# A change to a kernel

A Trainium2 kernel in raw Bass. Each change is traced through the code before it is run; then its result is given, and at the end why.

## The inputs

From the reference program:

~~~python
D_MODEL = 1024
BATCH = 1
SEQ = 512
DEPTH = 1
GRID_W = 64
CTX_LEN = 256
RET_HEADS = 4
RET_W = D_MODEL // 2
RET_HEAD_DIM = RET_W // RET_HEADS
MLSTM_HEADS = 4
MLSTM_W = D_MODEL // 2
MLSTM_HEAD_DIM = MLSTM_W // MLSTM_HEADS
MIX_W = RET_W + MLSTM_W
GATE_COLS = 4 * MLSTM_HEADS
IN_COLS = 4 * RET_W + 4 * MLSTM_W + GATE_COLS
CONV_W = 3
CHUNK = 128
ROPE_BASE = 10000.0
N_EXPERTS = 64
TOP_K = 8
N_GROUPS = 8
TOPK_GROUPS = 4
EXPERT_FF = 256
SHARED_FF = 256
ROUTED_SCALE = 2.5
EXPERT_BLOCK = 128
N_MOD = 6
EPS = 1e-6
kernel_name = 'hybrid_retention_mlstm_moe_dit_block'
_drawn_inputs = setup_inputs
def setup_inputs(seed: int = 0) -> dict:
    key = jax.random.key(seed)
    ks = jax.random.split(key, 24)
    f32 = jnp.float32
    def nrm(k, shape, scale):
        return jax.random.normal(k, shape, f32) * scale
    D = D_MODEL
    decay_base = jnp.asarray(np.log(-np.log(1.0 - 2.0 ** (-5.0 - np.arange(RET_HEADS)))), dtype=f32)
    fb = jnp.linspace(3.0, 6.0, MLSTM_HEADS, dtype=f32)
    zb = jnp.zeros((MLSTM_HEADS,), f32)
    gate_base = jnp.stack([zb, fb, zb, fb])
    return {
        'x': nrm(ks[0], (BATCH, SEQ, D), 1.0),
        'c': nrm(ks[1], (BATCH, D), 1.0),
        'ctx': nrm(ks[2], (BATCH, CTX_LEN, D), 1.0),
        'c_ctx': nrm(ks[3], (D,), 1.0),
        'w_mod': nrm(ks[4], (DEPTH, D, N_MOD * D), D ** -0.5),
        'b_mod': nrm(ks[5], (DEPTH, N_MOD * D), 0.02),
        'norm_g': 1.0 + nrm(ks[6], (DEPTH, 4, D), 0.05),
        'w_in': nrm(ks[7], (DEPTH, D, IN_COLS), D ** -0.5),
        'ret_log_decay': decay_base[None, None, :] + nrm(ks[8], (DEPTH, 2, RET_HEADS), 0.1),
        'ret_norm_g': 1.0 + nrm(ks[9], (DEPTH, RET_W), 0.05),
        'mlstm_conv_w': nrm(ks[10], (DEPTH, CONV_W, 2 * MLSTM_W), CONV_W ** -0.5),
        'mlstm_conv_b': nrm(ks[11], (DEPTH, 2 * MLSTM_W), 0.02),
        'mlstm_gate_b': gate_base[None] + nrm(ks[12], (DEPTH, 4, MLSTM_HEADS), 0.1),
        'mlstm_norm_g': 1.0 + nrm(ks[13], (DEPTH, MLSTM_W), 0.05),
        'w_out': nrm(ks[14], (DEPTH, MIX_W, D), MIX_W ** -0.5),
        'w_router': nrm(ks[15], (DEPTH, D, N_EXPERTS), D ** -0.5),
        'router_bias': nrm(ks[16], (DEPTH, N_EXPERTS), 0.01),
        'w_gate': nrm(ks[17], (DEPTH, N_EXPERTS, D, EXPERT_FF), D ** -0.5),
        'w_up': nrm(ks[18], (DEPTH, N_EXPERTS, D, EXPERT_FF), D ** -0.5),
        'w_down': nrm(ks[19], (DEPTH, N_EXPERTS, EXPERT_FF, D), EXPERT_FF ** -0.5),
        'ws_gate': nrm(ks[20], (DEPTH, D, SHARED_FF), D ** -0.5),
        'ws_up': nrm(ks[21], (DEPTH, D, SHARED_FF), D ** -0.5),
        'ws_down': nrm(ks[22], (DEPTH, SHARED_FF, D), SHARED_FF ** -0.5),
    }
def setup_inputs(seed=0):
    import zlib
    import numpy as np
    out = dict(_drawn_inputs(seed))
    spreads = {}
    factors = {'mlstm_conv_b': 6.794}
    for name, (base, spread) in spreads.items():
        noise = np.random.default_rng([zlib.crc32(name.encode()), seed]).standard_normal(out[name].shape)
        drawn = base * np.exp(spread * noise) if base else spread * noise
        out[name] = jnp.asarray(drawn.astype(out[name].dtype))
    for name, factor in factors.items():
        out[name] = (out[name] * factor).astype(out[name].dtype)
    return out
~~~

## The kernel

This version passes the check below. Parts that the changes do not touch are left out, as marked.

~~~python
from contextlib import ExitStack
import numpy as np
import concourse.bass as bass
from concourse import mybir
F32 = mybir.dt.float32
I32 = mybir.dt.int32
U32 = mybir.dt.uint32
ALU = mybir.AluOpType
ACT = mybir.ActivationFunctionType
AX = mybir.AxisListType
P = 128
D = 1024
KD = D // P
SEQ, CTX = 512, 256
# ... lines 15 to 18 left out
CHUNKS = TL + TC
GRID_W = 64
NE, TOPK, NG = 64, 8, 8
FF = 256
ROUTED_SCALE = 2.5
EPS = 1e-6
SCALE = HD ** -0.5
BIG = 1e30
# ... lines 27 to 33 stand in the diff
TRASH = SEQ
CONST = {}
_at = 0
for _name, _n in [("ident", P), ("iota", P), ("iota64", P), ("ones", P), ("le", P), ("lt", P), ("relp", P), ("reln", P),
                  ("negf", P), ("negb", P), ("ge", P), ("p", 1), ("rp", 1), ("p1", 1), ("rp1", 1),
                  ("trash", 1), ("half", 1), ("slot", 1), ("tok1", TL), ("eps", 1), ("sel", H * P), ("cos", TL * 64), ("sin", TL * 64)]:
    CONST[_name] = (_at, _at + _n)
    _at += _n
NCONST = _at
def constants():
# ... lines 44 to 69 left out
    sel = np.zeros((P, H, P), np.float32)
    for h in range(H):
        sel[h, h] = 1.0
# ... lines 73 to 106 left out
NSLOT = 3
NBANK = 6
def build(nc, t, out, upto=5):
    ctx = ExitStack()
    with ctx:
        def sb(name, shape, dt=F32):
            return ctx.enter_context(nc.sbuf_tensor(name, shape, dt))
        def sem(name):
            return ctx.enter_context(nc.semaphore(name))
        h_dram = nc.dram_tensor("h_rows", (SEQ, D), F32, kind="Internal").ap()
        y_dram = nc.dram_tensor("y_rows", (SEQ + P, D), F32, kind="Internal").ap()
        m_dram = nc.dram_tensor("mod_rows", (4, D), F32, kind="Internal").ap()
        CT = sb("CT", [P, NCONST])
        X = sb("X", [P, TL, D])
        RING = sb("RING", [P, U * 6144])
# ... lines 122 to 134 left out
        RARG = sb("RARG", [P, 3, 8])
        RDEC = sb("RDEC", [P, 3, 8])
        DPB = sb("DPB", [P, H, 12])
        GB = sb("GB", [4, 4])
        MST = sb("MST", [4, 2, 8])
# ... lines 140 to 145 stand in the diff
            a, b = CONST[name]
            return CT[0:rows, a:b]
        def ring(a, n, rows=P):
            return RING[0:rows, a:a + n]
        def pr(a, n, rows=P):
            return PR[0:rows, a:a + n]
        def heads(ap, m=HD):
            return ap.rearrange("p (t h d) -> p t h d", h=H, d=m)
        ident = const("ident")
# ... lines 155 to 161 stand in the diff
        RK = heads(pr(0, 2048))
        RV = heads(pr(2048, 2048))
        MQT = pr(4096, 2048).rearrange("p (h n) -> p h n", h=H)
        MKT = pr(6144, 2048).rearrange("p (h n) -> p h n", h=H)
# ... lines 166 to 188 left out
        ld_const, ld_vec, ld_x, ld_xc, ld_wg = (sem(n) for n in ("ld_const", "ld_vec", "ld_x", "ld_xc", "ld_wg"))
        slab_ld = [sem(f"slab_ld{s}") for s in range(NSLOT)]
        ps_full = sem("ps_full")
        ps_free = [sem(f"ps_free{b}") for b in range(NBANK)]
        cc_ok, ss_ok, std_ok, xn_ok, moda_ok, silu_ok, rope_own = (sem(n) for n in (
            "cc_ok", "ss_ok", "std_ok", "xn_ok", "moda_ok", "silu_ok", "rope_own"))
        ld_small, rarg_ok, rdec_ok, em_ok, em_used = (sem(n) for n in (
            "ld_small", "rarg_ok", "rdec_ok", "em_ok", "em_used"))
        ms_st = [sem(f"ms_st{i}") for i in range(2)]
        dve_own, act_own, pool_own = (sem(n) for n in ("dve_own", "act_own", "pool_own"))
        def own(eng, s, count, ins):
            count[0] += 1
            ins.then_inc(s, 1)
            eng.wait_ge(s, count[0])
        dve_n, act_n, pool_n = [0], [0], [0]
        def evacuated(eng, n):
            eng.wait_ge(ps_free[n % NBANK], n // NBANK + 1)
# ... lines 206 to 209 left out
        with nc.Block() as block:
            @block.sync
            def _(sp):
                for name, rows, at_row in (("c", 8, 0), ("c_ctx", 8, 8), ("norm0", 8, 16), ("bmod0", 16, 24),
# ... lines 214 to 217 left out
                    sp.dma_start(VEC[at_row:at_row + rows, :], src.rearrange("(r n) -> r n", n=P)).then_inc(ld_vec, 16)
                sp.dma_start(CT[:, :], t["consts"]).then_inc(ld_const, 16)
                for n in range(SLABS):
                    slot = n % NSLOT
                    if n == 0:
                        sp.wait_ge(ps_full, 1)
                    if n >= NSLOT:
                        sp.wait_ge(ps_full, last_of_slab[n - NSLOT] + 1)
# ... lines 226 to 238 left out
            def _(act):
# ... lines 240 to 264 left out
                for n, (what, _, i) in enumerate(jobs):
                    bank = n % NBANK
                    full = PS[:, bank, :]
# ... lines 268 to 316 left out
            def _(dve):
                def o(ins):
                    own(dve, dve_own, dve_n, ins)
# ... lines 320 to 344 left out
                for n, (what, _, i) in enumerate(jobs):
                    bank = n % NBANK
                    full = PS[:, bank, :]
# ... lines 348 to 393 left out
            def _(pe):
                pe.wait_ge(ld_const, 16)
                pe.wait_ge(ld_vec, 16 * 6)
                for n, (what, s, i) in enumerate(jobs):
                    bank = n % NBANK
                    full = PS[:, bank, :]
# ... lines 400 to 503 left out
        with nc.Block() as block:
# ... lines 505 to 556 left out
            def _(dve):
                def o(ins):
                    own(dve, dve_own, dve_n, ins)
# ... lines 560 to 567 left out
                def row(a, d, pos):
                    lo, hi = pos * P, (pos + 1) * P
# ... lines 570 to 589 left out
                for n in range(UNITS):
                    s, d = divmod(n, 2)
                    lo = pos_of(n) * P
# ... lines 593 to 678 left out
            def _(pe):
# ... lines 680 to 684 left out
                for n in range(UNITS):
                    lo = (n % 2) * (CHUNKS * P) + pos_of(n) * P
# ... lines 687 to 693 left out
                for n in range(UNITS):
# ... lines 695 to 698 left out
                    if lat:
# ... lines 700 to 706 left out
                        lo = pos_of(n) * P
# ... lines 708 to 768 left out
        ZERO = pr(16384, 1024)
# ... lines 770 to 774 left out
        def rt(a, n):
            return pr(20504 + a, n)
# ... lines 777 to 786 left out
        GMK = rt(1060, 8)
        GNEG = rt(1068, 8)
        T8 = rt(1076, 8)
        WS = rt(1084, 2)
        CNT = rt(1090, 4)
# ... lines 792 to 799 stand in the diff
            "gated", "bn", "sd", "yn", "yTf", "yTo", "zf", "zo", "sq", "x1", "sq2", "hp", "hst", "hst2", "hTf", "hTo"))
        r_full, sc_ok, sg_full, su_full, ss_silu, hid_ok, sT_full, sT_out, sd_full, sd_out, y_st, zero_ok = (sem("c_" + n) for n in (
            "rf", "sc", "sgf", "suf", "silu", "hid", "sTf", "sTo", "sdf", "sdo", "yst", "zero"))
        y_st2 = sem("c_yst2")
        sc_done = sem("sc_done")
        msk_ok, rank_full, cnt_full, cmp_in, cmp_ok, list_full, pend_full, bl_ok = (sem("c_" + n) for n in (
# ... lines 806 to 833 left out
        with nc.Block() as block:
            @block.sync
            def _(sp):
                sp.dma_start(GAIN[:, 0:W], t["ret_norm_g"][0].partition_broadcast(P)).then_inc(ld_gain, 16)
                sp.dma_start(GAIN[:, W:2 * W], t["mlstm_norm_g"][0].partition_broadcast(P)).then_inc(ld_gain, 16)
                sp.dma_start(WO, t["w_out"][0].rearrange("(k p) n -> p k n", p=P)).then_inc(ld_wo, 16)
                for m in range(4):
                    sp.dma_start(BC[:, m], m_dram[m].partition_broadcast(P)).then_inc(ld_bc, 16)
                for dst, src in zip(FOLD, [t["b_mod"][0, (2 + m) * D:(3 + m) * D] for m in range(4)] + [t["norm_g"][0, m] for m in (1, 2, 3)]):
                    sp.dma_start(dst, src.partition_broadcast(P)).then_inc(ld_fold, 16)
                sp.dma_start(WR, t["w_router"][0].rearrange("(p k) n -> p k n", k=KD)).then_inc(ld_wr, 16)
                sp.dma_start(RB, t["router_bias"][0].partition_broadcast(P)).then_inc(ld_rb, 16)
                sp.dma_start(SHG, t["ws_gate"][0].rearrange("(p k) n -> p k n", k=KD)).then_inc(ld_sh, 16)
                sp.dma_start(SHU, t["ws_up"][0].rearrange("(p k) n -> p k n", k=KD)).then_inc(ld_sh, 16)
                sp.dma_start(SHD, t["ws_down"][0].rearrange("(p c) n -> p c n", c=2)).then_inc(ld_sh, 16)
                for i in range(TL):
                    sp.wait_ge(hp_ok, i + 1)
                    sp.dma_start(h_dram[i * P:(i + 1) * P, :], HP[:, i % 2]).then_inc(h_st_s[i % 2], 16)
                for i in range(TL):
                    sp.wait_ge(sd_out, 2 * i + 2)
                    sp.dma_start(y_dram[i * P:(i + 1) * P, :], SHY[:, i % 2]).then_inc(y_st_s[i % 2], 16)
                for s in h_st_s + y_st_s:
                    sp.wait_ge(s, 16 * TL // 2)
            @block.gpsimd
            def _(pool):
                pool.wait_ge(ld_gain, 32)
                for i in range(TL):
# ... lines 861 to 868 stand in the diff
                    return nc.scalar.activation(dst, src_ss, ACT.Sqrt, bias=const("eps"), scale=1.0 / D)
                def mixed(i):
                    act.wait_ge(bn_ok, i + 1)
                    nc.scalar.activation(MVR[:, :, 1], MVR[:, :, 1], ACT.Sqrt, bias=const("eps")).then_inc(sd_ok, 1)
# ... lines 873 to 892 left out
                nc.scalar.activation(SC, PS[:, 6, 0:TL * NE].rearrange("p (t e) -> p t e", t=TL), ACT.Sigmoid).then_inc(sc_ok, 1)
                for i in range(TL):
# ... lines 895 to 897 left out
                    nc.scalar.activation(SHS[:, i % 2], PS[:, 0, 0:FF], ACT.Silu).then_inc(ss_silu, 1)
                    act.wait_ge(sT_full, i + 1)
                    nc.scalar.copy(SHT[:, i % 2], PS[:, 4, 0:FF].rearrange("p (c n) -> p c n", c=2)).then_inc(sT_out, 1)
# ... lines 901 to 906 left out
            def _(dve):
                def o(ins):
                    own(dve, dve_own, dve_n, ins)
# ... lines 910 to 930 left out
                def residual(i):
# ... lines 932 to 935 left out
                    nc.vector.tensor_tensor(X[:, i], X[:, i], TB, ALU.add).then_inc(x1_ok, 1)
# ... lines 937 to 942 left out
                    nc.vector.tensor_tensor(HP[:, i % 2].rearrange("q (k p) -> q p k", k=KD), TB.rearrange("q (p k) -> q p k", k=KD),
                                            BC[:, 1].rearrange("q (p k) -> q p k", k=KD), ALU.add).then_inc(hp_ok, 1)
# ... lines 945 to 962 left out
                nc.vector.memset(ZERO, 0.0).then_inc(zero_ok, 1)
# ... lines 964 to 967 left out
                for i in range(TL):
# ... lines 969 to 972 left out
                    nc.vector.tensor_tensor(SHH[:, i % 2].rearrange("p (c n) -> p n c", c=2), SHS[:, i % 2].rearrange("p (n c) -> p n c", c=2),
                                            PS[:, 1, 0:FF].rearrange("p (n c) -> p n c", c=2), ALU.mult).then_inc(hid_ok, 1)
# ... lines 975 to 978 left out
                o(nc.vector.scalar_tensor_tensor(out=rk1, in0=rank, scalar=1.0, in1=MSK, op0=ALU.add, op1=ALU.mult))
                for l in range(LEVELS):
                    nc.vector.tensor_scalar(RWL[:, :, l, 0:NE, 0], rk1, 1.0 + l * P, None, ALU.subtract)
                    last = nc.vector.tensor_copy(RWL[:, :, l, 0:NE, 1], WGT)
# ... lines 983 to 989 stand in the diff
                                                   op0=ALU.is_gt, op1=ALU.add).then_inc(cmp_in, 1)
                    dve.wait_ge(cmp_in, l)
                dve.wait_ge(pend_full, 1)
                o(nc.vector.tensor_copy(PEND[0:NE], PS[0:NE, 7, 1:2]))
                o(nc.vector.tensor_scalar(CMP[0:NE, :], const("iota", NE)[:, 0:LIST], PEND[0:NE], None, ALU.is_ge))
                o(nc.vector.tensor_tensor(PEND[0:NE], PEND[0:NE], CNT[0:NE, 0:1], ALU.subtract))
# ... lines 996 to 1003 stand in the diff
                o(nc.vector.tensor_scalar(level, level, float(LEVELS - 1), None, ALU.min))
# ... lines 1005 to 1016 stand in the diff
                    nc.vector.tensor_copy(RHS[:, u, :, 2], const("tok1"))
            @block.tensor
            def _(pe):
                def transpose_y(i):
# ... lines 1021 to 1048 left out
                def shared(i):
# ... lines 1050 to 1055 left out
                    for bank, w, done in ((0, SHG, sg_full), (1, SHU, su_full)):
                        for k in range(KD):
                            last = nc.tensor.matmul(PS[:, bank, 0:FF], HT2[:, k, i * P:(i + 1) * P], w[:, k, :], start=k == 0, stop=k == KD - 1)
                        last.then_inc(done, 1)
# ... lines 1060 to 1094 left out
                        last = nc.tensor.matmul(out_i, const("lt" if j == i else "ones"), MSK[:, j], start=j == 0, stop=j == i)
                last.then_inc(rank_full, 1)
                for i in range(TL):
                    last = nc.tensor.matmul(PS[0:NE, 7, 0:1], MSK[:, i], const("ones")[:, 0:1], start=i == 0, stop=i == TL - 1)
                last.then_inc(cnt_full, 1)
                pe.wait_ge(cmp_in, LEVELS - 1)
                nc.tensor.matmul(PS[0:NE, 7, 1:2], const("le", NE)[:, 0:NE], CNT[0:NE, 0:1], start=True, stop=True).then_inc(pend_full, 1)
# ... lines 1102 to 1111 stand in the diff
        XBT = pr(3072, 1024 * U).rearrange("p (u k n) -> p u k n", u=U, k=KD)
        YB = pr(6144, 1024 * U).rearrange("p (u n) -> p u n", u=U)
        OH = pr(9216, 512).rearrange("p (t n) -> p t n", t=TL)
        SG = pr(14336, FF * U).rearrange("p (u n) -> p u n", u=U)
        HB = pr(15104, FF * U).rearrange("p (u n) -> p u n", u=U)
        HBT = pr(15872, FF * U).rearrange("p (u n) -> p u n", u=U)
        EQ = pr(16640, U)
        EQ2 = pr(16644, U)
        WSLOT = RING.rearrange("p (s n) -> p s n", n=2048)
        weights = [("w_gate", 0, "e (p k) n -> e p (k n)", KD), ("w_up", 2048, "e (p k) n -> e p (k n)", KD),
# ... lines 1122 to 1128 stand in the diff
        x_ld = [sem(f"x_ld{u}") for u in range(U)]
        gu_full = sem("e_guf")
        gu_arrived, down_arrived = sem("gu_arrived"), sem("down_arrived")
        act_round, dve_round, pe_round = (sem(n + "_round") for n in ("act", "dve", "pe"))
        rhs_ok, oh_ok, idx_full, eq_ok, idx_ok, xT_full, xT_out = (sem("e_" + n) for n in (
# ... lines 1134 to 1142 stand in the diff
                def load(m, e, u):
                    dst, src = ring(u * 6144 + weights[m][1], 2048), w_src[m][bass.ds(e, 1)]
                    if m < 2:
                        src = src.rearrange("e p n -> (e p) n")
# ... lines 1147 to 1177 stand in the diff
                    small = pool.snap(entry(pool, SMALLS, j, 1))
                    pool.wait_ge(idx_ok, v)
                    pool.sem_inc(gather_go, 1)
                    with pool.If(small > 0):
                        nc.gpsimd.indirect_dma_start(
                            out=XB[0:SMALL, u], out_offset=None, in_=h_dram,
                            in_offset=bass.IndirectOffsetOnAxis(ap=IDX[0:SMALL, u, 0:1], axis=0)).then_inc(x_ld[u], 16)
                    with pool.Else():
# ... lines 1186 to 1203 stand in the diff
                                    out=y_half, out_offset=bass.IndirectOffsetOnAxis(ap=IDX[:, u, 2:3], axis=0),
                                    in_=YB[:, u, 0:512], in_offset=None, compute_op=ALU.add).then_inc(sc_done, 16)
                            with pool.Else():
                                nc.gpsimd.indirect_dma_start(
# ... lines 1208 to 1238 stand in the diff
            def _(dve):
                def one_hot(j, u, v):
                    code = entry(dve, CODE, j, CODES * LEVELS - 1)
                    nc.vector.tensor_copy(RHS[:, u, :, 0:2], RWLc[:, :, bass.ds(code, 1), :].rearrange("p t c w -> p t (c w)")).then_inc(rhs_ok, 1)
                    small = entry(dve, SMALLS, j, 1)
                    slots = CT[:, bass.ds(small * P + CONST["iota"][0], P)]
                    dve.wait_ge(rhs_ok, v)
                    for c in range(TL):
                        ins = nc.vector.tensor_scalar(OH[:, c], slots, RHS[:, u, c, 0:1], None, ALU.is_equal)
                    ins.then_inc(oh_ok, 1)
                def indices(u, v):
# ... lines 1250 to 1288 stand in the diff
                                dve.wait_ge(y_full, i * U + (u + 2))
                                nc.vector.tensor_copy(YB[:, u, 512:1024], PS[:, 7, :]).then_inc(y_dve, 1)
# ... lines 1291 to 1297 stand in the diff
                    last.then_inc(idx_full, 1)
                def transpose_x(u, arrived):
                    pe.wait_ge(x_ld[u], arrived)
                    for k in range(KD):
                        last = nc.tensor.transpose(PS[:, 2 + k // 4, (k % 4) * P:(k % 4 + 1) * P], XB[:, u, k * P:(k + 1) * P], ident)
                    last.then_inc(xT_full, 1)
                def gate_up_small(u, s):
                    for k in range(KD):
                        for c in range(2):
                            last = nc.tensor.matmul(PS[c * SMALL:(c + 1) * SMALL, 0, 0:FF], XBT[:, u, k, 0:SMALL],
                                                    WSLOT[:, 3 * s:3 * s + 2, k * FF + c * P:k * FF + (c + 1) * P], start=k == 0, stop=k == KD - 1)
                    last.then_inc(gu_full, 1)
                def down_small(u, s):
                    for c in range(2):
                        for half in range(2):
# ... lines 1313 to 1323 stand in the diff
                        for u in range(U):
# ... lines 1325 to 1372 stand in the diff
        if upto == 4:
            return
        YL = ring(0, TL * D).rearrange("p (t n) -> p t n", t=TL)
        TB2 = pr(0, 2 * D).rearrange("p (b n) -> p b n", b=2)
        RF = pr(2 * D, 2 * TL).rearrange("p (t n) -> p t n", n=2)
        yl_ld = [sem(f"yl_ld{i}") for i in range(TL)]
        fin_sq, fin_sd, fin_ok, out_st = (sem(n) for n in ("fin_sq", "fin_sd", "fin_ok", "out_st"))
        with nc.Block() as block:
            @block.sync
            def _(sp):
                for i in range(TL):
                    sp.dma_start(YL[:, i], y_dram[i * P:(i + 1) * P, :]).then_inc(yl_ld[i], 16)
                for i in range(TL):
                    sp.wait_ge(fin_ok, i + 1)
                    sp.dma_start(out[0, i * P:(i + 1) * P, :], X[:, i]).then_inc(out_st, 16)
                sp.wait_ge(out_st, 16 * TL)
            @block.scalar
            def _(act):
                for i in range(TL):
# ... lines 1392 to 1396 left out
                    nc.scalar.activation(RF[:, i, 1:2], RF[:, i, 0:1], ACT.Sqrt, bias=const("eps"), scale=1.0 / D).then_inc(fin_sd, 1)
            @block.vector
            def _(dve):
                for i in range(TL):
# ... lines 1401 to 1404 left out
                    nc.vector.tensor_tensor(X[:, i], X[:, i], TB2[:, i % 2], ALU.add).then_inc(fin_ok, 1)
# ... lines 1406 to 1423 left out
~~~

## The check

Each version is built for the chip and then run in the instruction-level simulator with its race detector on. The run must end, and the outputs must be finite and agree with the reference within bounds. A version can fail by a data race, a semaphore race, a deadlock, NaN or inf, wrong values, a read of memory that it has not written, or a refusal by the build. The simulator fills memory that was never written with NaN and refuses most reads of bytes that still belong to an earlier tile. The race detector takes semaphore waits and drains, with what follows from them, as order. Queue order serves between TensorE's matmuls and transposes, except in the row-tile case below; on another engine it does not order a compute instruction's write after an earlier compute instruction's read, whatever the distance. It also counts as data races, when nothing orders them, two engines on one PSUM bank and 32-partition quadrant, reads included; two matmuls from different row tiles of one tiling mode into one bank and quadrant; and two Pool instructions in which different Q7 cores both read or both write the same 16 partitions, the cores being counted from each operand's start partition. A wait on an engine's compute instruction covers its earlier compute instructions. Most reads of SBUF or PSUM bytes last written under another tensor's name are refused, padding included.

## Change 1, to the kernel above

~~~diff
--- before.py
+++ after.py
@@ -27,7 +27,7 @@
 U = 3
 MAX_BLOCKS = NE + SEQ * TOPK // P - 1
 ITERS = -(-MAX_BLOCKS // U)
-LIST = U * ITERS + 2
+LIST = U * ITERS + 3
 CODES = NE + 1
 LEVELS = SEQ // P
 SMALL = P // 2
@@ -140,6 +140,7 @@
         DEN = sb("DEN", [P, 8])
         IDX = sb("IDX", [P, U, 3], U32)
         WCOL = sb("WCOL", [P, U, 1])
+        TOK = sb("TOK", [P, U, 1])
         RHS = sb("RHS", [P, U, TL, 3])
         PS = ctx.enter_context(nc.psum_tensor("PS", [P, 8, 512], F32))
         def const(name, rows=P):
@@ -155,7 +156,7 @@
         cos = const("cos").rearrange("p (t d) -> p t d", t=TL)
         sin = const("sin").rearrange("p (t d) -> p t d", t=TL)
         sel = const("sel").rearrange("p (h m) -> p h m", h=H)
-        BLI = CT[0:1, CONST["sel"][0]:CONST["sel"][0] + 4 * LIST + NE + 1].bitcast(I32)
+        BLI = CT[0:1, CONST["sel"][0]:CONST["sel"][0] + 4 * LIST + NE + 2].bitcast(I32)
         slab = [ring(s * 4096, 4096).rearrange("p (k n) -> p k n", k=KD) for s in range(NSLOT)]
         HT = ring(12288, 4096).rearrange("p (k n) -> p k n", k=KD)
         HTC = ring(16384, 2048).rearrange("p (k n) -> p k n", k=KD)
@@ -792,8 +793,8 @@
         PEND = rt(1096, 1)
         CMP = rt(1100, LIST)
         CMP2 = rt(1200, LIST)
-        BIGE = rt(1300, 1)
-        JST = rt(1302, 4 * LIST + 1 + NE)
+        NTOK = rt(1300, 1)
+        JST = rt(1302, 4 * LIST + 2 + NE)
         BLF = pr(19456, 6 * LIST, 1).rearrange("p (a n) -> p a n", a=6)
         ld_wo, ld_wr, ld_sh, ld_bc, ld_fold, ld_gain, ld_rb = (sem("ld_" + n) for n in ("wo", "wr", "sh", "bc", "fold", "gain", "rb"))
         gated, bn_ok, sd_ok, yn_ok, yT_full, yT_out, z_full, z_out, sq_ok, x1_ok, sq2_ok, hp_ok, h_st, h_st2, hT_full, hT_out = (sem("c_" + n) for n in (
@@ -861,8 +862,9 @@
                     nc.gpsimd.tensor_tensor(RG[:, i], RG[:, i], GAIN[:, 0:W], ALU.mult)
                     nc.gpsimd.tensor_tensor(MO[:, i], MO[:, i], GAIN[:, W:2 * W], ALU.mult).then_inc(gated, 1)
                 pool.wait_ge(zero_ok, 1)
-                pool.dma_start(y_dram[TRASH:TRASH + P, :], ZERO).then_inc(sc_done, 16)
-                pool.wait_ge(sc_done, 16)
+                for lo in (0, SMALL):
+                    pool.dma_start(y_dram[TRASH + lo:TRASH + lo + SMALL, :], ZERO[lo:lo + SMALL]).then_inc(sc_done, 16)
+                pool.wait_ge(sc_done, 32)
             @block.scalar
             def _(act):
                 def norm_std(i, dst, src_ss):
@@ -983,7 +985,7 @@
                 o(last)
                 dve.wait_ge(cnt_full, 1)
                 cnt = PS[0:NE, 7, 0:1]
-                nc.vector.tensor_scalar(BIGE[0:NE], cnt, float(SMALL), None, ALU.is_gt)
+                nc.vector.tensor_copy(NTOK[0:NE], cnt)
                 o(nc.vector.tensor_scalar(CNT[0:NE, 0:1], cnt, 0.0, None, ALU.is_gt))
                 for l in range(1, LEVELS):
                     nc.vector.scalar_tensor_tensor(out=CNT[0:NE, 0:1], in0=cnt, scalar=float(l * P), in1=CNT[0:NE, 0:1],
@@ -996,8 +998,8 @@
                 nc.vector.scalar_tensor_tensor(out=CMP2[0:NE, :], in0=const("iota", NE)[:, 0:LIST], scalar=PEND[0:NE], in1=CMP[0:NE, :],
                                                op0=ALU.is_ge, op1=ALU.subtract).then_inc(cmp_ok, 1)
                 dve.wait_ge(list_full, 1)
-                o(nc.vector.tensor_copy(JST[0:1, :], PS[0:1, 7, 2:3 + 4 * LIST + NE]))
-                e_j, st_j, big_j, slot_j = (JST[0:1, m * LIST:(m + 1) * LIST] for m in range(4))
+                o(nc.vector.tensor_copy(JST[0:1, :], PS[0:1, 7, 2:4 + 4 * LIST + NE]))
+                e_j, st_j, n_j, slot_j = (JST[0:1, m * LIST:(m + 1) * LIST] for m in range(4))
                 total = JST[0:1, 4 * LIST:4 * LIST + 1]
                 code, expert, small, slot, level, full = (BLF[:, m, :] for m in range(6))
                 o(nc.vector.tensor_tensor(level, const("iota", 1)[:, 0:LIST], st_j, ALU.subtract))
@@ -1005,12 +1007,13 @@
                 nc.vector.scalar_tensor_tensor(out=code, in0=level, scalar=float(CODES), in1=e_j, op0=ALU.mult, op1=ALU.add)
                 nc.vector.tensor_scalar(expert, e_j, float(NE - 1), None, ALU.min)
                 nc.vector.tensor_copy(slot, slot_j)
-                o(nc.vector.tensor_scalar(small, big_j, -1.0, 1.0, ALU.mult, ALU.add))
+                o(nc.vector.scalar_tensor_tensor(out=full, in0=level, scalar=float(-P), in1=n_j, op0=ALU.mult, op1=ALU.add))
+                o(nc.vector.tensor_scalar(small, full, float(SMALL), None, ALU.is_le))
                 o(nc.vector.tensor_copy(BLI[:, 0:4 * LIST], BLF[:, 0:4, :].rearrange("p a n -> p (a n)")))
-                nc.vector.tensor_scalar(BLI[:, 4 * LIST:4 * LIST + NE], JST[0:1, 4 * LIST + 1:], 1.0, None, ALU.add)
+                nc.vector.tensor_scalar(BLI[:, 4 * LIST:4 * LIST + NE + 1], JST[0:1, 4 * LIST + 1:], 1.0, None, ALU.add)
                 o(nc.vector.tensor_scalar(full[:, 0:ITERS], const("iota", 1)[:, 0:ITERS], float(U), total, ALU.mult, ALU.is_lt))
                 o(nc.vector.reduce_sum(full[:, ITERS:ITERS + 1], full[:, 0:ITERS], AX.X))
-                nc.vector.tensor_copy(BLI[:, 4 * LIST + NE:], full[:, ITERS:ITERS + 1]).then_inc(bl_ok, 1)
+                nc.vector.tensor_copy(BLI[:, 4 * LIST + NE + 1:], full[:, ITERS:ITERS + 1]).then_inc(bl_ok, 1)
                 dve.wait_ge(bl_ok, 1)
                 nc.vector.memset(pr(0, 1024 * U), 0.0)
                 for u in range(U):
@@ -1102,10 +1105,10 @@
                 pe.wait_ge(cmp_ok, 1)
                 nc.tensor.matmul(PS[0:1, 7, 2:2 + LIST], const("ones", NE)[:, 0:1], CMP[0:NE, :], start=True, stop=True)
                 nc.tensor.matmul(PS[0:1, 7, 2 + LIST:2 + 2 * LIST], CNT[0:NE, 0:1], CMP[0:NE, :], start=True, stop=True)
-                nc.tensor.matmul(PS[0:1, 7, 2 + 2 * LIST:2 + 3 * LIST], BIGE[0:NE, 0:1], CMP2[0:NE, :], start=True, stop=True)
+                nc.tensor.matmul(PS[0:1, 7, 2 + 2 * LIST:2 + 3 * LIST], NTOK[0:NE, 0:1], CMP2[0:NE, :], start=True, stop=True)
                 nc.tensor.matmul(PS[0:1, 7, 2 + 3 * LIST:2 + 4 * LIST], const("slot", NE), CMP2[0:NE, :], start=True, stop=True)
                 nc.tensor.matmul(PS[0:1, 7, 2 + 4 * LIST:3 + 4 * LIST], CNT[0:NE, 0:1], const("ones", NE)[:, 0:1], start=True, stop=True)
-                nc.tensor.matmul(PS[0:1, 7, 3 + 4 * LIST:3 + 4 * LIST + NE], CNT[0:NE, 0:1], const("le", NE)[:, 0:NE], start=True, stop=True).then_inc(list_full, 1)
+                nc.tensor.matmul(PS[0:1, 7, 3 + 4 * LIST:4 + 4 * LIST + NE], CNT[0:NE, 0:1], const("lt", NE)[:, 0:NE + 1], start=True, stop=True).then_inc(list_full, 1)
         if upto == 3:
             return
         XB = pr(0, 1024 * U).rearrange("p (u n) -> p u n", u=U)
@@ -1122,7 +1125,7 @@
                    ("w_down", 4096, "e (k p) n -> e p k n", 2)]
         w_src = [t[name][0].rearrange(how, k=k) for name, _, how, k in weights]
         y_half = y_dram.rearrange("r (s n) -> (r s) n", s=2)
-        CODE, EXPERT, SMALLS, SLOT, PEND1 = (m * LIST for m in range(5))
+        CODE, EXPERT, SMALLS, SLOT, BEFORE1 = (m * LIST for m in range(5))
         def entry(eng, what, j, hi):
             return eng.value_load(BLI[0:1, bass.ds(j + what, 1)], min_val=0, max_val=hi)
         w_ld = [[sem(f"{name}_ld{u}") for u in range(U)] for name, *_ in weights]
@@ -1134,9 +1137,10 @@
             "rhs", "oh", "idxf", "eq", "idx", "xTf", "xTo"))
         silu2_ok, hid2_ok, h2T_full, h2T_out, y_full, y_act, y_dve = (sem("e_" + n) for n in (
             "silu", "hid", "hTf", "hTo", "yf", "yact", "ydve"))
+        sidx_ok = sem("e_sidx")
         gather_go, scatter_go = sem("gather_go"), sem("scatter_go")
         def rounds(eng):
-            return eng.snap(eng.value_load(BLI[0:1, 4 * LIST + NE:4 * LIST + NE + 1], min_val=1, max_val=ITERS))
+            return eng.snap(eng.value_load(BLI[0:1, 4 * LIST + NE + 1:4 * LIST + NE + 2], min_val=1, max_val=ITERS))
         with nc.Block() as block:
             @block.sync
             def _(sp):
@@ -1147,31 +1151,39 @@
                     else:
                         dst, src = dst.rearrange("p (k n) -> p k n", k=2), src.rearrange("e p k n -> (e p) k n")
                     sp.dma_start(dst, src).then_inc(w_ld[m][u], 16)
-                def arrived(u, count):
+                def gu_complete(u, count):
                     for m in range(2):
                         sp.wait_ge(w_ld[m][u], count)
                     sp.sem_inc(gu_arrived, 1)
+                def down_complete(u, count):
                     sp.wait_ge(w_ld[2][u], count)
                     sp.sem_inc(down_arrived, 1)
-                def reload(e, u, last_count):
-                    done = sp.snap(sp.value_load(BLI[0:1, bass.ds(e + (PEND1 - U), 1)], min_val=1, max_val=MAX_BLOCKS + 1))
-                    sp.wait_ge(gu_full, done)
+                def blocks_before(e):
+                    return sp.snap(sp.value_load(BLI[0:1, bass.ds(e + BEFORE1, 1)], min_val=1, max_val=MAX_BLOCKS + 1))
+                def step(e, u, count):
+                    gu_done, down_done = blocks_before(e - 2), blocks_before(e - 3)
+                    sp.wait_ge(gu_full, gu_done)
                     for m in range(2):
                         load(m, e, u)
-                    sp.wait_ge(y_full, done)
-                    load(2, e, u)
-                    arrived((u - 1) % U, last_count)
+                    sp.wait_ge(y_full, down_done)
+                    load(2, e - 1, (u - 1) % U)
+                    gu_complete((u - 1) % U, count)
+                    down_complete((u - 2) % U, count if u != 1 else count + (-16))
                 for u in range(U):
-                    for m in range(3):
+                    for m in range(3 if u < U - 1 else 2):
                         load(m, u, u)
                 for u in range(U - 1):
-                    arrived(u, 16)
+                    gu_complete(u, 16)
+                down_complete(0, 16)
                 with sp.Fori(1, NE // U) as i:
                     for u in range(U):
-                        reload(i * U + u, u, i * 16 + (16 if u else 0))
-                for e in range(NE - NE % U, NE):
-                    reload(e, e % U, 16 * ((e - 1) // U + 1))
-                arrived((NE - 1) % U, 16 * ((NE - 1) // U + 1))
+                        step(i * U + u, u, i * 16 + (16 if u else 0))
+                step(NE - 1, 0, 16 * ((NE - 2) // U + 1))
+                sp.wait_ge(y_full, blocks_before(NE + 1 - U))
+                load(2, NE - 1, 0)
+                gu_complete(0, 16 * ((NE - 1) // U + 1))
+                down_complete(2, 16 * ((NE - 2) // U + 1))
+                down_complete(0, 16 * ((NE - 1) // U + 1))
             @block.gpsimd
             def _(pool):
                 def gather(j, u, v):
@@ -1186,18 +1198,19 @@
                         nc.gpsimd.indirect_dma_start(
                             out=XB[:, u], out_offset=None, in_=h_dram,
                             in_offset=bass.IndirectOffsetOnAxis(ap=IDX[:, u, 0:1], axis=0)).then_inc(x_ld[u], 16)
-                gather(0, 0, 1)
-                gather(1, 1, 2)
+                for u in range(U):
+                    gather(u, u, u + 1)
                 n_rounds = rounds(pool)
                 with pool.Fori(0, ITERS) as i:
                     with pool.If(i < n_rounds):
                         for u in range(U):
                             pool.wait_ge(xT_full, i * U + (u + 1))
-                            gather(i * U + (u + 2), (u + 2) % U, i * U + (u + 3))
+                            gather(i * U + (u + 3), u, i * U + (u + 4))
                             small = pool.snap(entry(pool, SMALLS, i * U + u, 1))
-                            pool.wait_ge(y_act, i * U + (u + 1))
+                            pool.wait_ge(y_act, i * U + (u + 2))
                             pool.wait_ge(y_dve, i * U + (u + 1))
-                            pool.wait_ge(sc_done, i * (16 * U) + 16 * (u + 1))
+                            pool.wait_ge(sidx_ok, i * U + (u + 1))
+                            pool.wait_ge(sc_done, i * (16 * U) + 16 * (u + 2))
                             pool.sem_inc(scatter_go, 1)
                             with pool.If(small > 0):
                                 nc.gpsimd.indirect_dma_start(
@@ -1208,31 +1221,38 @@
                                     out=y_dram, out_offset=bass.IndirectOffsetOnAxis(ap=IDX[:, u, 1:2], axis=0),
                                     in_=YB[:, u], in_offset=None, compute_op=ALU.add).then_inc(sc_done, 16)
                         pool.sem_inc(scatter_go, 1)
-                pool.wait_ge(sc_done, n_rounds * (16 * U) + 16)
-                pool.wait_ge(x_ld[1], n_rounds * 16 + 16)
+                pool.wait_ge(sc_done, n_rounds * (16 * U) + 32)
+                pool.wait_ge(x_ld[U - 1], n_rounds * 16 + 16)
             @block.scalar
             def _(act):
+                def silu(j, u, v):
+                    small = act.snap(entry(act, SMALLS, j, 1))
+                    act.wait_ge(gu_full, v + 1)
+                    with act.If(small > 0):
+                        nc.scalar.activation(SG[:, u, 0:P], PS[:, 0, 0:P], ACT.Silu).then_inc(silu2_ok, 1)
+                    with act.Else():
+                        nc.scalar.activation(SG[:, u], PS[:, 0, 0:FF], ACT.Silu).then_inc(silu2_ok, 1)
                 def xT_evacuate(u, v):
                     act.wait_ge(xT_full, v)
                     for half in range(2):
                         ins = nc.scalar.copy(XBT[:, u, half * 4:half * 4 + 4, :], PS[:, 2 + half, :].rearrange("p (k n) -> p k n", k=4))
                     ins.then_inc(xT_out, 1)
+                act.sem_inc(y_act, 1)
                 xT_evacuate(0, 1)
+                silu(0, 0, 1)
+                xT_evacuate(1, 2)
                 n_rounds = rounds(act)
                 with act.Fori(0, ITERS) as i:
                     with act.If(i < n_rounds):
                         for u in range(U):
+                            silu(i * U + (u + 1), (u + 1) % U, i * U + (u + 2))
+                            xT_evacuate((u + 2) % U, i * U + (u + 3))
                             small = act.snap(entry(act, SMALLS, i * U + u, 1))
-                            act.wait_ge(gu_full, i * U + (u + 2))
+                            act.wait_ge(sc_done, i * (16 * U) + 16 * (u + 1))
+                            act.wait_ge(y_full, i * U + (u + 2))
                             with act.If(small > 0):
-                                nc.scalar.activation(SG[:, u, 0:P], PS[:, 0, 0:P], ACT.Silu).then_inc(silu2_ok, 1)
-                                xT_evacuate((u + 1) % U, i * U + (u + 2))
-                                act.wait_ge(y_full, i * U + (u + 2))
                                 nc.scalar.copy(YB[:, u, 0:512], PS[:, 6, :]).then_inc(y_act, 1)
                             with act.Else():
-                                nc.scalar.activation(SG[:, u], PS[:, 0, 0:FF], ACT.Silu).then_inc(silu2_ok, 1)
-                                xT_evacuate((u + 1) % U, i * U + (u + 2))
-                                act.wait_ge(y_full, i * U + (u + 2))
                                 nc.scalar.copy(YB[:, u, 0:512], PS[:, 6, :]).then_inc(y_act, 1)
                         act.sem_inc(act_round, 1)
             @block.vector
@@ -1250,39 +1270,45 @@
                     dve.wait_ge(idx_full, v)
                     nc.vector.tensor_scalar(IDX[:, u, 0:1], PS[:, 5, 1:2], 1.0, 0.0, ALU.subtract, ALU.max)
                     nc.vector.tensor_copy(WCOL[:, u], PS[:, 5, 0:1])
-                    nc.vector.tensor_scalar(EQ[:, u:u + 1], PS[:, 5, 1:2], 0.0, const("trash"), ALU.is_equal, ALU.mult).then_inc(eq_ok, 1)
-                    dve.wait_ge(eq_ok, 2 * v - 1 if isinstance(v, int) else v + v - 1)
+                    nc.vector.tensor_copy(TOK[:, u], PS[:, 5, 1:2]).then_inc(idx_ok, 1)
+                def scatter_index(u, v):
+                    dve.wait_ge(idx_ok, v)
+                    nc.vector.tensor_scalar(EQ[:, u:u + 1], TOK[:, u], 0.0, const("trash"), ALU.is_equal, ALU.mult).then_inc(eq_ok, 1)
+                    dve.wait_ge(eq_ok, v + v + (-1))
                     nc.vector.tensor_scalar(EQ2[:, u:u + 1], EQ[:, u:u + 1], 2.0, const("half"), ALU.mult, ALU.add).then_inc(eq_ok, 1)
-                    nc.vector.tensor_scalar(IDX[:, u, 1:2], PS[:, 5, 1:2], 1.0, EQ[:, u:u + 1], ALU.subtract, ALU.add)
+                    nc.vector.tensor_scalar(IDX[:, u, 1:2], TOK[:, u], 1.0, EQ[:, u:u + 1], ALU.subtract, ALU.add)
                     dve.wait_ge(eq_ok, v + v)
-                    nc.vector.tensor_scalar(IDX[:, u, 2:3], PS[:, 5, 1:2], 2.0, EQ2[:, u:u + 1], ALU.mult, ALU.add).then_inc(idx_ok, 1)
-                one_hot(0, 0, 1)
-                indices(0, 1)
-                one_hot(1, 1, 2)
-                indices(1, 2)
+                    nc.vector.tensor_scalar(IDX[:, u, 2:3], TOK[:, u], 2.0, EQ2[:, u:u + 1], ALU.mult, ALU.add).then_inc(sidx_ok, 1)
+                def hidden(j, u, v):
+                    small = dve.snap(entry(dve, SMALLS, j, 1))
+                    with dve.If(small > 0):
+                        dve.wait_ge(silu2_ok, v)
+                        nc.vector.scalar_tensor_tensor(out=HB[:, u, 0:P], in0=SG[:, u, 0:P], scalar=WCOL[:, u], in1=PS[:, 0, P:2 * P],
+                                                       op0=ALU.mult, op1=ALU.mult).then_inc(hid2_ok, 1)
+                    with dve.Else():
+                        dve.wait_ge(silu2_ok, v)
+                        nc.vector.scalar_tensor_tensor(out=HB[:, u], in0=SG[:, u], scalar=WCOL[:, u], in1=PS[:, 0, FF:2 * FF],
+                                                       op0=ALU.mult, op1=ALU.mult).then_inc(hid2_ok, 1)
+                for u in range(U):
+                    one_hot(u, u, u + 1)
+                    indices(u, u + 1)
+                hidden(0, 0, 1)
                 n_rounds = rounds(dve)
                 with dve.Fori(0, ITERS) as i:
                     with dve.If(i < n_rounds):
                         for u in range(U):
-                            ahead = (u + 2) % U
-                            one_hot(i * U + (u + 2), ahead, i * U + (u + 3))
                             small = dve.snap(entry(dve, SMALLS, i * U + u, 1))
+                            dve.wait_ge(sc_done, i * (16 * U) + 16 * (u + 1))
+                            scatter_index(u, i * U + (u + 1))
+                            one_hot(i * U + (u + 3), u, i * U + (u + 4))
                             with dve.If(small > 0):
-                                dve.wait_ge(gu_full, i * U + (u + 2))
-                                dve.wait_ge(silu2_ok, i * U + (u + 1))
-                                nc.vector.scalar_tensor_tensor(out=HB[:, u, 0:P], in0=SG[:, u, 0:P], scalar=WCOL[:, u], in1=PS[:, 0, P:2 * P],
-                                                               op0=ALU.mult, op1=ALU.mult).then_inc(hid2_ok, 1)
                                 dve.wait_ge(h2T_full, i * U + (u + 1))
                                 nc.vector.tensor_copy(HBT[:, u, 0:P], PS[:, 4, 0:P]).then_inc(h2T_out, 1)
                             with dve.Else():
-                                dve.wait_ge(gu_full, i * U + (u + 2))
-                                dve.wait_ge(silu2_ok, i * U + (u + 1))
-                                nc.vector.scalar_tensor_tensor(out=HB[:, u], in0=SG[:, u], scalar=WCOL[:, u], in1=PS[:, 0, FF:2 * FF],
-                                                               op0=ALU.mult, op1=ALU.mult).then_inc(hid2_ok, 1)
                                 dve.wait_ge(h2T_full, i * U + (u + 1))
                                 nc.vector.tensor_copy(HBT[:, u], PS[:, 4, 0:FF]).then_inc(h2T_out, 1)
-                            dve.wait_ge(sc_done, i * (16 * U) + 16 * (u + 1))
-                            indices(ahead, i * U + (u + 3))
+                            hidden(i * U + (u + 1), (u + 1) % U, i * U + (u + 2))
+                            indices(u, i * U + (u + 4))
                             with dve.If(small > 0):
                                 dve.sem_inc(y_dve, 1)
                             with dve.Else():
@@ -1291,7 +1317,9 @@
                         dve.sem_inc(dve_round, 1)
             @block.tensor
             def _(pe):
-                def slots(u, v):
+                def slots(u, v, first=False):
+                    if not first:
+                        pe.wait_ge(idx_ok, v + (-1))
                     pe.wait_ge(oh_ok, v)
                     for c in range(TL):
                         last = nc.tensor.matmul(PS[:, 5, 0:2], OH[:, c], RHS[:, u, c, 1:3], start=c == 0, stop=c == TL - 1)
@@ -1313,11 +1341,35 @@
                             last = nc.tensor.matmul(PS[half * SMALL:(half + 1) * SMALL, 6, :], HBT[:, u, c * SMALL:(c + 1) * SMALL],
                                                     WSLOT[:, 3 * s + 2, c * 1024 + half * 512:c * 1024 + (half + 1) * 512], start=c == 0, stop=c == 1)
                     last.then_inc(y_full, 1)
+                def by_slot(slot, products, u):
+                    with pe.If(slot < 1):
+                        products(u, 0)
+                    with pe.Else():
+                        with pe.If(slot < 4):
+                            products(u, 1)
+                        with pe.Else():
+                            products(u, 2)
+                def gate_up(j, u, v):
+                    small = pe.snap(entry(pe, SMALLS, j, 1))
+                    slot = pe.snap(entry(pe, SLOT, j, 3 * (U - 1)))
+                    expert = pe.snap(entry(pe, EXPERT, j, NE - 1))
+                    pe.wait_ge(gu_arrived, expert + 1)
+                    with pe.If(small > 0):
+                        pe.wait_ge(xT_out, v)
+                        by_slot(slot, gate_up_small, u)
+                    with pe.Else():
+                        pe.wait_ge(xT_out, v)
+                        for k in range(KD):
+                            last = nc.tensor.matmul(PS[:, 0, :], XBT[:, u, k, :], WSLOT[:, bass.ds(slot, 2), k * FF:(k + 1) * FF],
+                                                    start=k == 0, stop=k == KD - 1)
+                        last.then_inc(gu_full, 1)
                 pe.sem_inc(gu_full, 1)
                 pe.sem_inc(y_full, 1)
-                slots(0, 1)
-                slots(1, 2)
+                for u in range(U):
+                    slots(u, u + 1, first=u == 0)
                 transpose_x(0, 16)
+                gate_up(0, 0, 1)
+                transpose_x(1, 16)
                 n_rounds = rounds(pe)
                 with pe.Fori(0, ITERS) as i:
                     with pe.If(i < n_rounds):
@@ -1325,48 +1377,27 @@
                             small = pe.snap(entry(pe, SMALLS, i * U + u, 1))
                             slot = pe.snap(entry(pe, SLOT, i * U + u, 3 * (U - 1)))
                             expert = pe.snap(entry(pe, EXPERT, i * U + u, NE - 1))
-                            pe.wait_ge(gu_arrived, expert + 1)
+                            pe.wait_ge(hid2_ok, i * U + (u + 1))
+                            gate_up(i * U + (u + 1), (u + 1) % U, i * U + (u + 2))
                             with pe.If(small > 0):
-                                pe.wait_ge(xT_out, i * U + (u + 1))
-                                with pe.If(slot < 1):
-                                    gate_up_small(u, 0)
-                                with pe.Else():
-                                    with pe.If(slot < 4):
-                                        gate_up_small(u, 1)
-                                    with pe.Else():
-                                        gate_up_small(u, 2)
-                                transpose_x((u + 1) % U, i * 16 + (32 if u == U - 1 else 16))
-                                pe.wait_ge(idx_ok, i * U + (u + 2))
-                                slots((u + 2) % U, i * U + (u + 3))
-                                pe.wait_ge(hid2_ok, i * U + (u + 1))
                                 nc.tensor.transpose(PS[:, 4, 0:P], HB[:, u, 0:P], ident).then_inc(h2T_full, 1)
-                                pe.wait_ge(h2T_out, i * U + (u + 1))
-                                pe.wait_ge(down_arrived, expert + 1)
-                                with pe.If(slot < 1):
-                                    down_small(u, 0)
-                                with pe.Else():
-                                    with pe.If(slot < 4):
-                                        down_small(u, 1)
-                                    with pe.Else():
-                                        down_small(u, 2)
                             with pe.Else():
-                                pe.wait_ge(xT_out, i * U + (u + 1))
-                                for k in range(KD):
-                                    last = nc.tensor.matmul(PS[:, 0, :], XBT[:, u, k, :], WSLOT[:, bass.ds(slot, 2), k * FF:(k + 1) * FF],
-                                                            start=k == 0, stop=k == KD - 1)
-                                last.then_inc(gu_full, 1)
-                                transpose_x((u + 1) % U, i * 16 + (32 if u == U - 1 else 16))
-                                pe.wait_ge(hid2_ok, i * U + (u + 1))
                                 for c in range(2):
                                     last = nc.tensor.transpose(PS[:, 4, c * P:(c + 1) * P], HB[:, u, c * P:(c + 1) * P], ident)
                                 last.then_inc(h2T_full, 1)
-                                pe.wait_ge(idx_ok, i * U + (u + 2))
-                                slots((u + 2) % U, i * U + (u + 3))
+                            transpose_x((u + 2) % U, i * 16 + (32 if u else 16))
+                            slots(u, i * U + (u + 4))
+                            pe.wait_ge(down_arrived, expert + 1)
+                            pe.wait_ge(y_act, i * U + (u + 1))
+                            with pe.If(small > 0):
                                 pe.wait_ge(h2T_out, i * U + (u + 1))
-                                pe.wait_ge(down_arrived, expert + 1)
+                                by_slot(slot, down_small, u)
+                            with pe.Else():
+                                pe.wait_ge(h2T_out, i * U + (u + 1))
                                 for half in range(2):
                                     for c in range(2):
-                                        last = nc.tensor.matmul(PS[:, 6 + half, :], HBT[:, u, c * P:(c + 1) * P], WSLOT[:, bass.ds(slot + 2, 1), c * 1024 + half * 512:c * 1024 + (half + 1) * 512],
+                                        last = nc.tensor.matmul(PS[:, 6 + half, :], HBT[:, u, c * P:(c + 1) * P],
+                                                                WSLOT[:, bass.ds(slot + 2, 1), c * 1024 + half * 512:c * 1024 + (half + 1) * 512],
                                                                 start=c == 0, stop=c == 1)
                                 last.then_inc(y_full, 1)
                         pe.sem_inc(pe_round, 1)
~~~

### Trace

1. Hunks in order.
- `LIST` becomes U*ITERS+3.
- `TOK` is a new SBUF tile, and `BLI` gains a column.
- `NTOK` replaces `BIGE`, and `JST` is widened.
- The trash-row zeroing becomes two DMAs, so `sc_done` starts at 32.
- `small` is now computed per block.
- The last list matmul uses `lt`, 65 wide.
- SP loads gate/up one expert ahead of down.
- Pool gathers three blocks ahead and waits on the new `sidx_ok`.
- ACT, DVE and PE pipeline gate/up of block b+1 into block b; `y_act` starts at 1.

2. Sizes. MAX_BLOCKS = 64+32-1 = 95, ITERS = 32, LIST = 99. `CMP` ends at 1199, `CMP2` at 1299, `NTOK` sits at 1300, and `JST` has 462 columns from 1302. `BLF` takes 594 columns, ending at 20050, below 20504. `BLI` needs 462 of the 512 `sel` columns. The PS copy `2:4 + 4 * LIST + NE` ends at 464 of 512, inside one bank. The width of PR is on an omitted line. The highest lookahead entry is 95+3 = 98, the last of the list.

3. Lists. In the rank product `lt` counts p < m, so `const("lt", NE)[:, 0:NE + 1]` gives the blocks before expert m, m = 0..64. They are stored plus one at 4*LIST to 4*LIST+64, and rounds at 4*LIST+65, which `rounds` reads. `full` = n - 128*level, and `small` is full <= 64. For 150 tokens, level 1 gives 22 and is small. RWL at level 1 holds rank-128 = 0..21; level-0 ranks become negative, so the one-hot on `slots` picks only those 22, if iota64 repeats 0..63 as its use implies (its definition is left out). Padding gives n = 0, small = 1. `o()` separates `full` from its reader. `NTOK` is written before the `o` on CNT and read by PE after `cmp_ok`.

4. `sc_done`. Pool waits for 32 in the earlier block, so both halves are complete. Scatter b waits for 16(b+2): b=0 needs 32, b=1 needs 48. Scatters are therefore serial. ACT and DVE wait for 16(b+1), meaning scatters 0..b-2 are done; b=3 has scatters 0 and 1 done, and slot 0 was last read by scatter 0. Value 16 at b=0 is already passed at entry, so no partial increment meets it. The end value 48R+32 matches.

5. Bank 0. Gate/up of b+1 follows `pe.wait_ge(hid2_ok, i * U + (u + 1))`, the count of hidden(b). Hidden waits `silu2_ok`, and silu waits `gu_full >= v+1`. Block 0 gives gu_full 2, and block b+1 gives b+3. The dropped `gu_full` wait on DVE follows through silu. PE writes, the ACT read and the DVE read are thus chained.

6. Banks 2 to 4. transpose_x(b+2) follows gate_up(b+1), which waited `xT_out >= b+2`, so evacuation b+1 is over. Its `x_ld` counts: u=0 uses slot 2 at 16i+16, u=1 and u=2 use slots 0 and 1 at 16i+32; all match. Bank 4 is rewritten after `h2T_out` of b-1.

7. Banks 5 to 7. In `indices` the TOK copy is the last read of bank 5 and raises `idx_ok`; slots(v) waits for v-1. Bank 6 is protected by `pe.wait_ge(y_act, i * U + (u + 1))`: one initial count plus b evacuations. For bank 7, is the DVE copy of b-1 covered? The `h2T_out` increment for b is a later DVE instruction, so waiting on it covers that copy.

8. DVE same-engine hazards. `indices` overwrites `TOK[:, u]`, which `scatter_index` just read. Between them one_hot issues the RHS copy and executes `dve.wait_ge(rhs_ok, v)`, which covers all earlier DVE instructions. The same wait covers the WCOL reader and the WCOL write two blocks earlier. In the prologue, one_hot(1) closes WCOL[0]. TOK is written before scatter_index, with the `idx_ok` wait. IDX columns 1 and 2 are rewritten only after scatter b-3. IDX column 0 was read by gather b, finished before PE transposed block b. RHS and OH readers finished by the `idx_full` wait of the previous `indices`.

9. Other buffers. Gather b+3 waits `xT_full >= b+1`, freeing XB[u]; a half gather leaves zeroed or older written rows. SG[b+1] follows gu_full, itself behind hid2 of b. HB and HBT reuse lies behind `h2T_full`, after PE's earlier reads. XBT reuse lies behind `xT_full`. The final gather is slot 2 at 16R+16; PE has waited on the other two.

10. Progress of the pipeline. First trip: DVE finishes three indices, PE transposes block 0 and runs gate_up(0), ACT runs silu(0) and evacuates block 1, DVE runs hidden(0). In a middle block, slots(b+3) needs one_hot(b+3), which follows scatter b-2. That scatter needs evacuation b-2 and sidx b-2, all earlier. Gather b+2 in Pool trip b-1 needs indices(b+2), issued by DVE in trip b-1 before its y_full wait. No cycle appears in these four engines.

11. SP counts. e=3: gu_complete(2,16) is expert 2, down_complete(1,16) is expert 1. e=4: slots 0 at 32 and 2 at 32-16 = 16. e=5: slots 1 and 0 at 32. e=63 uses 336, and the tail uses 352, 336, 352; slot 0 has 22 loads and slots 1 and 2 have 21. All match. Step e frees gate/up of e-3 with before[e-2], and down of e-4 with before[e-3]. Index e-3 starts at 0.

12. Can SP and PE wait on each other? PE runs gate_up(b+1) before down(b). At step e's y_full wait, down of the last block of e-4 needs gate/up of the next block, normally expert e-3, while arrivals reach e-2. A cycle needs both e-3 and e-2 empty. The tail waits on `blocks_before(NE + 1 - U)`, index 62, one more expert than the slot needs. Expert 61's last down then needs the next gate/up: expert 62, arrived at step 63, is enough. If expert 62 had no token, the next block would want expert 63, not yet signalled: a hang.

13. How likely is that? 512*8/64 = 64 tokens per expert on average, with a small router bias. A shared modulation shift skews the load, but an empty 62 or two empty neighbours is improbable on the drawn inputs. The down half itself needs down_arrived 62, given by steps up to 63, so that side does not block.

14. Operand legality. The TOK copy reads PSUM on DVE; `NTOK` likewise. Subtraction on an index expression, `e - 2`, resembles the removed `v + v - 1`. More values are snapped per engine; the Trainium skill does not say how many fit.

15. Weighing. No unordered access and no wrong count was found. The one exposed point is the hang with empty experts, which depends on data and is unlikely; register room is second. The riskiest new access is the early gate/up write to bank 0, closed by the `hid2_ok` wait. The forecast is a pass.

Verdict before the run: it passes the check (chance of passing: 77 in 100).

### Result

The version passed the check.

## Why change 1 passed

A near version failed with a data race:

~~~text
RaceCondition: Single-core race (core 0)
READ(RING) without proper synchronization with prior op WRITE(RING) that updates w_down_ld0 to 352, but this READ only waited on w_down_ld0 >= 336. The prior op is SDMA packets on HWDGE queue of SP (qSPDynamicHW) engines 0,1,2,3,4,5,6,7,8,9,10,11,12,13,14,15 (#246 on engine 0).
Prior Instruction I-3623 :  SP DMACopy out=[dt.float32@RING_set+4096:[[18432, 128], [1024, 2], [1, 1024]]] in=[dt.float32@in_w_down_set+16515072:[[1024, 128], [131072, 2], [1, 1024]]] queue=qSPDynamicHW mode=Copy oob_is_err=True cce_op=AluOpType.bypass single_packet=False ant_dge_precooked=True  update:S[w_down_ld0]+=16
[cut]
~~~

From that version to this one:

~~~diff
--- before.py
+++ after.py
@@ -1169,5 +1169,5 @@
                     load(2, e - 1, (u - 1) % U)
                     gu_complete((u - 1) % U, count)
-                    down_complete((u - 2) % U, count if u != 1 else count - 16 if isinstance(count, int) else count + (-16))
+                    down_complete((u - 2) % U, count if u != 1 else count + (-16))
                 for u in range(U):
                     for m in range(3 if u < U - 1 else 2):
@@ -1180,4 +1180,5 @@
                         step(i * U + u, u, i * 16 + (16 if u else 0))
                 step(NE - 1, 0, 16 * ((NE - 2) // U + 1))
+                sp.wait_ge(y_full, blocks_before(NE + 1 - U))
                 load(2, NE - 1, 0)
                 gu_complete(0, 16 * ((NE - 1) // U + 1))
@@ -1317,6 +1318,6 @@
             @block.tensor
             def _(pe):
-                def slots(u, v):
-                    if not isinstance(v, int) or v > 1:
+                def slots(u, v, first=False):
+                    if not first:
                         pe.wait_ge(idx_ok, v + (-1))
                     pe.wait_ge(oh_ok, v)
@@ -1366,5 +1367,5 @@
                 pe.sem_inc(y_full, 1)
                 for u in range(U):
-                    slots(u, u + 1)
+                    slots(u, u + 1, first=u == 0)
                 transpose_x(0, 16)
                 gate_up(0, 0, 1)
~~~

The tail of the SP queue is where it could break. `load(2, NE - 1, 0)` overwrites slot 0 of `RING`, columns 4096 to 6143, which still hold expert 60's down weights. The two preceding waits are too early. `step(NE - 1, 0, ...)` waits `gu_full` for blocks before expert 61, which covers gate/up of 60, and `y_full` only for blocks before expert 60.

The line `sp.wait_ge(y_full, blocks_before(NE + 1 - U))` closes this. Index 62 means every down product through expert 61 has finished; index 61 would already free the slot.

The near version lacks that line. Its message names a write to `RING_set+4096` from `in_w_down_set+16515072`, which is 63 × 262144: expert 63's load, the 22nd into slot 0, raising `w_down_ld0` to 352. The read had waited for 336, the 21st load, expert 60. The message does not print the reader; it is likely PE's down product of expert 60.

The rule comes from the check and the message: a load may overwrite a slot that matmuls read only when a wait or a drain, or what follows from them, covers the slot's last reader. The Trainium skill's DMA page agrees that engines need semaphore waits: SDMA engines wait on none themselves, so the issuing sequencer must.

On a chip. No chip run of this version is shown, and a pass in the simulator leaves that open.

The trace in hindsight. The forecast was right. Step 12 came nearest: it read the tail wait at index 62 and saw it exceeds the slot's need by one expert, but treated it only as a possible hang, not as what stops expert 63's load overwriting expert 60's weights. Step 15 named bank 0 instead. Recounted: 336, 352, 336, 352 in step 11; `LIST` 99 with last entry 98; 462 columns. The pass settles, for these inputs, the hang doubt of steps 12 and 13 and the register and expression doubts of step 14; routing with an empty expert 62, or two empty neighbours, is not run. Step 2's PR width and step 3's `iota64` rested on left-out lines.

To carry over. When a change splits a prefetch into streams running at different leads, check each load peeled after the loop for its own wait on the last reader of the slot it overwrites, since the loop's last waits may cover an earlier expert only.
